# A change to a kernel

A Trainium2 kernel in raw Bass. Each change is traced through the code before it is run; then its result is given, and at the end why.

## The inputs

From the reference program:

~~~python
D_MODEL = 1024
BATCH = 1
SEQ = 512
DEPTH = 2
PLE_DIM = 256
EPS = 1e-6
BLOCK = 128
SB_HEADS = 8
SB_DIM = 64
SB_WIDTH = SB_HEADS * SB_DIM
HG_HEADS = 4
HG_DK = 128
HG_DV = 128
HG_QK = HG_HEADS * HG_DK
HG_V = HG_HEADS * HG_DV
HG_CHUNK = 64
AB_SPLITS = [SB_WIDTH] * 3 + [HG_QK] * 2 + [HG_V] * 2
AB_IN = sum(AB_SPLITS)
AB_OUT = SB_WIDTH + HG_V
SW_HEADS = 16
SW_KV_HEADS = 4
SW_DIM = 64
SW_GROUP = SW_HEADS // SW_KV_HEADS
WINDOW = 128
C_IN = (SW_HEADS + 2 * SW_KV_HEADS) * SW_DIM
C_OUT = SW_HEADS * SW_DIM
N_BUCKETS = 32
MAX_DISTANCE = 128
D_FF = 2816
CONV_W = 3
N_EVEN = (DEPTH + 1) // 2
N_ODD = DEPTH // 2
DEPTH_2 = 1
CHUNK = 64
Q_BLOCK = 128
DIFF_HEADS = 8
DIFF_DH = 64
DIFF_W = DIFF_HEADS * 2 * DIFF_DH
CH_HEADS = 8
CH_DH = 64
CH_W = CH_HEADS * CH_DH
CH_LEFT = 8
REL_CLIP = 128
PEER_HEADS = 8
PEER_NKEYS = 128
PEER_NEXP = PEER_NKEYS * PEER_NKEYS
PEER_DKEY = 128
PEER_TOPK = 16
PEER_BLOCK = 128
IN_COLS = sum(IN_SIZES)
_drawn_inputs = setup_inputs
def setup_inputs(seed=0):
    out = dict(first_inputs(seed))
    for name, value in second_inputs(seed + 1).items():
        if name != "x":
            out[name + "_2"] = value
    return out
def setup_inputs(seed=0):
    import zlib
    import numpy as np
    out = dict(_drawn_inputs(seed))
    spreads = {}
    factors = {'mix_norm': 3.307,
     'hg_out_norm': 5.742,
     'q_norm': 8.0,
     'k_norm': 8.0,
     'sinks': 8.0,
     'ffn_norm': 3.113,
     'ffn_conv_b': 3.078,
     'ple_norm': 8.0,
     'norm1_w_2': 6.333,
     'b_gate_2': 8.0,
     'diff_lq1_2': 8.0,
     'diff_lk1_2': 5.402,
     'diff_lq2_2': 4.599,
     'diff_lk2_2': 3.41,
     'diff_subln_w_2': 8.0,
     'chunk_rel_bias_2': 8.0,
     'norm2_w_2': 8.0,
     'peer_wq_2': 6.434,
     'peer_keys_2': 6.447,
     'peer_u_2': 7.09,
     'peer_v_2': 6.433,
     'final_norm_w_2': 2.782}
    for name, (base, spread) in spreads.items():
        noise = np.random.default_rng([zlib.crc32(name.encode()), seed]).standard_normal(out[name].shape)
        drawn = base * np.exp(spread * noise) if base else spread * noise
        out[name] = __import__('jax').numpy.asarray(drawn.astype(out[name].dtype))
    for name, factor in factors.items():
        out[name] = (out[name] * factor).astype(out[name].dtype)
    return out
~~~

## The kernel

This version passes the check below. Parts that the changes do not touch are left out, as marked.

~~~python
import math
from contextlib import ExitStack, contextmanager
import numpy as np
import concourse.bass as bass
import concourse.mybir as mybir
F32 = mybir.dt.float32
F32R = mybir.dt.float32r
U32 = mybir.dt.uint32
I32 = mybir.dt.int32
ACT = mybir.ActivationFunctionType
ALU = mybir.AluOpType
AX = mybir.AxisListType
P = 128
TOKENS = 512
BLOCKS = TOKENS // P
DENSE_BLOCKS = BLOCKS - 1
DENSE = DENSE_BLOCKS * P
D_MODEL = 1024
D_TILES = D_MODEL // P
EPS = 1e-6
RING = 2
UNROLL = 4
SLOT_TILES = 16
# ... lines 24 to 29 left out
SW_HEADS, SW_KV = 16, 4
# ... lines 31 to 35 left out
CH_HEADS, REL_CLIP = 8, 128
PEER_HEADS, PEER_KEYS, TOPK = 8, 128, 16
# ... lines 38 to 41 left out
BUCKET_ROWS = 2 * WINDOW + P - 1
# ... lines 43 to 88 left out
class Split:
# ... lines 90 to 93 left out
    def await_tile(self, eng, n):
        if self.tile_made is not None:
            eng.wait_ge(self.tile_made, n + 1)
# ... lines 97 to 102 left out
def cut(ap, start, size):
    return ap[:, bass.ds(start, size)]
# ... lines 105 to 121 left out
        last = k.nc.tensor.matmul(out, left[a], right[b], start=start and n == 0, stop=stop and n == 2,
                                  skip_group_check=True)
# ... lines 124 to 126 left out
class Core:
    def __init__(self, nc, ctx, dram):
        self.nc, self.ctx, self.dram = nc, ctx, dram
# ... lines 130 to 132 left out
        self.ring = ctx.enter_context(nc.sbuf_tensor("weights_split", [P, RING * 2 * SLOT], F32R))
# ... lines 134 to 139 left out
        self.raw_in = [self.sem(f"weights_raw_in_{i}") for i in range(RING)]
        self.high_made = self.sem("weights_high_made")
        self.weights_ready = [self.sem(f"weights_split_{i}") for i in range(RING)]
        self.weights_used = [self.sem(f"weights_used_{i}") for i in range(RING)]
# ... lines 144 to 150 left out
        self.counts, self.kept = {}, {}
        self.tiles = 0
        self.pointer = 0
    def sbuf(self, name, shape):
        return self.ctx.enter_context(self.nc.sbuf_tensor(name, shape, F32))
    @contextmanager
    def scope(self, at=None):
        before = self.pointer
# ... lines 159 to 162 left out
    def take(self, columns, dtype=F32):
        self.named += 1
        at = self.arena + self.pointer
        self.pointer += (4 * columns + 31) // 32 * 32
        return self.nc.alloc_sbuf_tensor_at(f"memory_{self.named}", [P, columns], dtype, offset=at)[:, :]
# ... lines 168 to 170 left out
        before = self.counts.get(name, 0)
        self.counts[name] = before + count
        return before
    def sem(self, name):
        if self.period is None:
            return self.ctx.enter_context(self.nc.semaphore(name))
        self.period_sems.append(self.period.enter_context(self.nc.semaphore(name)))
        return self.period_sems[-1]
    def lasting(self, name):
        if name not in self.kept:
            self.kept[name] = self.ctx.enter_context(self.nc.semaphore(name))
        return self.kept[name]
    def sem_from_one(self, name):
        self.from_one.append(self.sem(name))
        return self.from_one[-1]
    def plan(self, periods):
        stages, before = [], []
        for make in periods:
# ... lines 189 to 193 left out
            before.append((self.period, self.period_sems))
# ... lines 195 to 218 left out
    def hold(self, eng):
        eng.sem_inc(self.held, 1)
    @property
    def slots(self):
# ... lines 223 to 229 left out
    def slot_begins(self, pe, place, turn):
        pe.wait_ge(self.weights_ready[place], turn * PIECES + PIECES)
    def piece_begins(self, pe, place, turn, piece):
        pe.wait_ge(self.weights_ready[place], turn * PIECES + piece + 1)
    def release_previous(self, matmul, place):
        matmul.then_inc(self.weights_used[(place - 1) % RING], 1)
class Bank:
    def __init__(self, k, engine, event=None, index=None):
# ... lines 238 to 242 left out
        self.before = k.users.get(index)
# ... lines 244 to 252 left out
    def await_filled(self, eng):
        eng.wait_ge(self.k.filled, self.fill)
    def await_read(self, eng):
        eng.wait_ge(*self.free)
class Held:
    def __init__(self, k, index, free):
        self.memory, self.before, self.free = k.banks[:, index, :], k.users.get(index), free
# ... lines 260 to 270 left out
def weight(k, pe, tile):
    slot, n = tile // SLOT_TILES, tile % SLOT_TILES
# ... lines 273 to 279 left out
        begun, last = split_product(k, bank.memory, weight(k, pe, first + kk), operand(kk), kk == 0, kk == ktiles - 1)
# ... lines 281 to 300 left out
        k.nc.scalar.activation(self.out.high(n), h, ACT.Copy, scale=k.column(self.gain, n)).then_inc(k.x_high, 1)
# ... lines 302 to 353 left out
def load_embedding(k, layer, common):
    def scalar(act):
        act.dma_start(common.embedding.rearrange("p (c t) -> p c t", c=PLE_TILES),
                      k.dram["p"][layer]).then_inc(common.embedding_in, 16)
# ... lines 358 to 388 left out
def normed_heads(k, normed, tiles, evacuate, parts, width, value_of, meet=False):
# ... lines 390 to 397 left out
    group = SLOT_TILES // span
    def tensor(pe):
# ... lines 400 to 404 left out
        for part in range(parts):
            for k0 in range(0, D_TILES, group):
                slot = (value_first + (part * D_TILES + k0) * span) // SLOT_TILES
# ... lines 408 to 545 left out
def layer_embedding(k, layer, common, normed, after_norm):
# ... lines 547 to 549 left out
    before = layer * D_TILES
    gates = [k.take(512) for _ in range(2)]
# ... lines 552 to 570 left out
    def vector(dve):
# ... lines 572 to 577 left out
        for n in range(D_TILES):
# ... lines 579 to 585 left out
            v.tensor_tensor(embedding.memory, embedding.memory, gates[n % 2], ALU.mult).then_inc(mixed, 1)
# ... lines 587 to 591 left out
    def scalar(act):
# ... lines 593 to 597 left out
        for n in range(D_TILES):
# ... lines 599 to 602 left out
            a.activation(gates[n % 2], gate.memory, ACT.Sigmoid).then_inc(gated, 1)
# ... lines 604 to 610 left out
class BiasRows:
# ... lines 612 to 620 left out
    def load(self, act):
        k = self.k
        act.dma_start(self.buckets[0:BUCKETS + 1, :], k.dram["buckets"][0:BUCKETS + 1, :]).then_inc(self.loaded, 16)
        act.dma_start(self.table, k.dram["chunk_table"].unsqueeze(1).broadcast_to(
            [CH_HEADS, P // CH_HEADS, 2 * REL_CLIP + 1])).then_inc(self.loaded, 16)
# ... lines 626 to 652 left out
    def await_written(self, eng):
        eng.wait_ge(self.written, 16 * self.STORES)
# ... lines 655 to 657 left out
def opening_layer(k, common, hn, after_norm):
# ... lines 659 to 663 left out
    load, await_columns, await_input, await_consts = load_inputs(k)
    normed_first = first_norm(k, normed, await_columns, await_input, await_consts)
    rows = BiasRows(k)
    def units(count, dtype=F32):
# ... lines 668 to 715 left out
    for t, count in enumerate(counts):
# ... lines 717 to 764 left out
    def tensor(pe):
# ... lines 766 to 772 left out
        def products():
            for part in range(2):
                for k0 in range(0, D_TILES, 4):
                    slot = (value_first + (part * D_TILES + k0) * BLOCKS) // SLOT_TILES
# ... lines 777 to 1147 left out
    def scalar(act):
# ... lines 1149 to 1165 left out
        def copy_k(i):
# ... lines 1167 to 1169 left out
            a.activation(cut(k_turned, 0, 384), cut(cross_banks[use_of["turn", i, 0] % 2].memory, 0, 384),
# ... lines 1171 to 1258 left out
    def load_all(act):
        load(act)
        rows.load(act)
        act.dma_start(masks, k.dram["masks"]).then_inc(masks_in, 16)
    return [Stage(scalar=load_all, meet=False), normed_first, Stage(tensor, vector, scalar, meet=False)]
class Columns:
    def __init__(self, k, count):
        self.memory, self.at = k.take(count), 0
# ... lines 1267 to 1269 left out
def window_layer(k, common, normed, after_norm):
# ... lines 1271 to 1301 left out
    made.append(Bank(k, "vector"))
    sums.append(Bank(k, "scalar"))
    value_banks.append(Bank(k, "scalar"))
    sums.append(Bank(k, "scalar"))
# ... lines 1306 to 1309 left out
    for t in range(LAST + 1):
        if 2 <= t <= STEPS + 1:
            turn_uses["probs", t - 2] = len(turn_free)
            turn_free.append((copied, t - 1))
        if t % 4 == 0 and 2 <= t // 4 + 1 < PAIRS:
            turn_uses["sums", t // 4 + 1] = len(turn_free)
            turn_free.append((rooted, t // 4))
# ... lines 1317 to 1335 left out
    def tensor(pe):
# ... lines 1337 to 1346 left out
        def opening_values(b):
            value_banks[b].await_free(pe)
            slot = value_first // SLOT_TILES
            if b == 0:
                k.slot_begins(pe, slot % RING, slot // RING)
            for kk in range(D_TILES):
                at = (2 * (slot % RING)) * SLOT + kk * 256
# ... lines 1354 to 1356 left out
                if b == 0 and kk == 0:
                    k.release_previous(begun, slot % RING)
# ... lines 1359 to 1430 left out
        def partial(bank, tile, operand, kk):
            begun, done = split_product(k, bank.memory, weight(k, pe, tile), operand(kk), kk == 0, kk == D_TILES - 1)
            if tile % SLOT_TILES == 0:
                k.release_previous(begun, tile // SLOT_TILES % RING)
# ... lines 1435 to 1449 left out
        def advance(count):
            for _ in range(count):
# ... lines 1452 to 1466 left out
    def vector(dve):
        v = k.nc.vector
        def factor(tile, count):
            v.reciprocal(tile, tile).then_inc(inverted, 1)
            dve.wait_ge(inverted, count)
# ... lines 1472 to 1510 left out
        order = [("late", 0, 0), ("query", 2, 0), ("query", 2, 1), ("late", 0, 1)]
# ... lines 1512 to 1563 left out
    def scalar(act):
        a = k.nc.scalar
        def load_table(i):
            act.dma_start(cut(table, 2 * i * BAND, 2 * BAND).rearrange("p (h n) -> p h n", h=2)[:, :, 0:2 * P],
                          skewed(k.dram["window_rows"][2 * i:2 * i + 2], 2, BUCKET_ROWS, 256)).then_inc(table_in[min(i, 2)], 16)
# ... lines 1569 to 1643 left out
def branches(k, common, normed, after_norm):
# ... lines 1645 to 1672 left out
    gates = common.work[0:2]
# ... lines 1674 to 1699 left out
    for t in range(LAST + 1):
        if 1 <= t <= STEPS:
            for f in range(of_step(t - 1)):
                turn_uses[t - 1, f] = len(turn_free)
                turn_free.append((copied, turn_number(t - 1, f) + 1))
        if t >= 8 and t % 4 == 0:
# ... lines 1706 to 1708 left out
            turn_free.append((k.x_low, made))
# ... lines 1710 to 1714 left out
    last = [(Bank(k, "vector"), Bank(k, None, (gated_c, n + 1)), Bank(k, None, (k.x_low, merged.made_before + n + 1)))
            for n in range(D_TILES)]
# ... lines 1717 to 1734 left out
    def tensor(pe):
# ... lines 1736 to 1809 left out
        def partial(bank, first, operand, ktiles, kk):
            begun, done = split_product(k, bank.memory, weight(k, pe, first + kk), operand(kk), kk == 0,
                                        kk == ktiles - 1)
            if (first + kk) % SLOT_TILES == 0:
                k.release_previous(begun, (first + kk) // SLOT_TILES % RING)
# ... lines 1815 to 1817 left out
        def advance(count):
            for _ in range(count):
# ... lines 1820 to 1841 left out
    def vector(dve):
# ... lines 1843 to 1949 left out
        for n in range(D_TILES):
# ... lines 1951 to 1961 left out
            v.tensor_tensor(of_c.memory, of_c.memory, gates[n % 2], ALU.mult).then_inc(second_done, 1)
# ... lines 1963 to 1973 left out
    def scalar(act):
# ... lines 1975 to 1980 left out
        def load_table(pair):
# ... lines 1982 to 1985 left out
            act.dma_start(cut(table, pair % 2 * 1024, 1024).rearrange("p (h n) -> p h n", h=2),
                          skewed(k.dram["chunk_rows"][2 * pair:2 * pair + 2], 2, TOKENS + P - 1, TOKENS)
# ... lines 1988 to 2041 left out
        for n in range(D_TILES):
# ... lines 2043 to 2045 left out
            a.activation(gates[n % 2], last[n][1].memory, ACT.Sigmoid, bias=k.column("b_gate", 8 + n)).then_inc(gated_c, 1)
# ... lines 2047 to 2056 left out
def expert_layer(k, common, normed):
    SLOTS, UNITS = PEER_KEYS // 2, 2 * PEER_KEYS
    BATCH, DEPTH, PORTION, GROUP, GROUPS_KEPT = 4, 4, 32, 4, 3
    batches, per_portion, portions = DENSE // BATCH, PORTION // BATCH, DENSE // PORTION
    lists = 2 * PEER_HEADS
# ... lines 2062 to 2073 stand in the diff
        for (u0, c0), (u1, c1) in zip(marks, marks[1:]):
            if unit <= u1:
                return c0 + (c1 - c0) * (unit - u0) // (u1 - u0)
        return marks[-1][1]
    def share(total, n, count):
        return range(n * total // count, (n + 1) * total // count)
# ... lines 2080 to 2085 left out
    with k.scope(at=B_AT):
        queries = k.take(D_TILES * TOKENS)
        turned = k.take(3 * DENSE)
        buffers = [k.take(2 * DENSE) for _ in range(2)]
# ... lines 2090 to 2095 left out
    with k.scope(at=X_AT):
        staging = [k.take(PEER_KEYS * PORTION) for _ in range(2)]
    with k.scope(at=scratch_at):
        hots = [k.take(2 * BATCH * P) for _ in range(DEPTH)]
        expert_f, expert, share_of, hid, applied = (k.take(P) for _ in range(5))
        result_sums, deviation, rstd, spare = k.take(2 * BLOCKS), k.take(2 * BLOCKS), k.take(BLOCKS), k.take(8)
        gathered = [k.take(D_MODEL) for _ in range(2)]
        assert k.pointer <= HN_AT
    with k.scope(at=X_AT):
# ... lines 2105 to 2112 stand in the diff
    with k.scope(at=B_AT):
        of_block = [k.take(D_MODEL) for _ in range(BLOCKS)]
    with k.scope(at=HN_AT):
        parts = [k.take(D_MODEL) for _ in range(2 * BLOCKS)]
    with k.scope(at=HN_AT):
# ... lines 2118 to 2121 left out
    ALWAYS = list(range(len(gathered)))
    gathered += of_block[0:DENSE_BLOCKS]
    ASKED = ALWAYS + list(range(len(ALWAYS), len(gathered)))
    gathered += [parts[5], parts[6]]
    LATE = ALWAYS + [len(gathered) - 2, len(gathered) - 1]
# ... lines 2127 to 2129 left out
    TAIL_FREE = 2 * DOTS - 24
    residual = k.nc.alloc_sbuf_tensor_at("experts_residual", [P, D_MODEL], F32, offset=k.arena)[:, :]
    gated = [cut(x, 0, DENSE) for x in common.work[2:4]]
# ... lines 2133 to 2140 left out
        return g % 3 != 2
    def operand_high(n):
        return cut(operand, n * DENSE, DENSE)
    def operand_low(n):
        return cut(operand, (4 + n) * DENSE, DENSE)
# ... lines 2146 to 2152 stand in the diff
            homes.append(LATE[(i - TAIL_FREE) % len(LATE)])
    uses, before = [], []
    for i, home in enumerate(homes):
        uses.append(homes[:i + 1].count(home))
        before.append(max([j for j in range(i) if homes[j] == home], default=None))
    (keys_in, normalised, scored, copied, order, exp_in, exp_out, chosen_ready, turned_up, emptied, activated, hot,
     weighted, made, matrix_copied, iota_placed, multiplied, high_made, ready, used, out_filled, gain_in, result_summed,
     result_sized, result_rooted, result_inverted, result_made, unit_begun, unit_high, residual_turned, residual_kept,
     tokens_turned, indexed, eaten, weighed, applied_made, scaled) = (k.lasting("experts_" + s) for s in (
         "keys_in", "normalised", "scored", "scores_copied", "order", "to_exp", "exped", "chosen", "turned", "emptied",
         "activated", "hot", "weighted", "made", "matrix_copied", "iota_placed", "multiplied", "high_made", "ready",
# ... lines 2164 to 2166 left out
    hidden_written = [k.lasting(f"experts_hidden_written_{n}") for n in range(2)]
    stored = [k.lasting(f"experts_stored_{n}") for n in range(2)]
    group_in = [k.lasting(f"experts_group_in_{n}") for n in range(GROUPS_KEPT)]
# ... lines 2170 to 2173 left out
    for n in range(D_TILES):
        query_banks.append(Bank(k, "vector"))
        if n == 0:
            normed.reserve_sums()
    k.hidden_first = first_slot = k.take_slots(2 * SLOTS)
    score_banks = [Held(k, n, (matrix_copied, batches - 1 + n)) for n in range(2)]
    scratch_bank = Held(k, 2, (weighted, batches // 3))
    index_f, best_cols = cut(scratch_bank.memory, 0, lists * TOPK), cut(scratch_bank.memory, 256, PEER_HEADS * TOPK)
    ranks_row, iota = cut(scratch_bank.memory, 384, TOPK), cut(scratch_bank.memory, 384, P)
    shares = cut(scratch_bank.memory, 0, DENSE)
    index4 = index_f.rearrange("p (s h r) -> p h s r", h=PEER_HEADS, s=2)
    hidden_banks = [Bank(k, None, (activated, n + 1), index=3 + n % 3) for n in range(PEER_KEYS)]
    token_banks = [Held(k, 6 + n, (eaten, DOTS)) for n in range(2)]
    tokens = k.banks[:, 6:8, :].rearrange("p b n -> p (b n)")
    out_banks = [Held(k, n, None) for n in range(2 * DENSE_BLOCKS)]
    matrix_after = {n: list(share(batches, n - MATRIX_FIRST, MATRIX_COUNT))
                    for n in range(MATRIX_FIRST, MATRIX_FIRST + MATRIX_COUNT)}
    def unit_place(unit):
        slot = first_slot + unit // 2
        return slot % RING, slot // RING
    def by_vector(unit):
        return unit >= PEER_KEYS and unit % 2 == 1
    def halves(unit):
        place, half = unit_place(unit)[0], unit % 2 * D_MODEL
# ... lines 2198 to 2201 left out
    def unit_begins(pe, unit):
        place, turn = unit_place(unit)
        pe.wait_ge(k.weights_ready[place], turn * PIECES + (unit % 2 + 1) * PIECES // 2)
    def release_unit(matmul, unit):
        if unit == 0:
# ... lines 2207 to 2212 stand in the diff
            if r == 0 and s == 0:
                pe.wait_ge(keys_in, 16)
                query_banks[-1].await_read(pe)
                for bank in score_banks:
# ... lines 2217 to 2228 left out
        def turn_residual():
            for bank in token_banks:
                bank.await_free(pe)
            for n in range(D_TILES):
                last = mm(tokens[:, n * P:(n + 1) * P], cut(k.h, n * TOKENS + DENSE, P), k.const("ident"), start=True,
# ... lines 2234 to 2242 left out
        def hidden(n):
# ... lines 2244 to 2246 left out
            for kk in range(D_TILES):
                if n == 0:
                    hn.await_tile(pe, kk)
                begun, last = split_product(k, by_block(cut(bank.memory, 0, DENSE)),
# ... lines 2251 to 2264 left out
        def matrix(g):
            if by_scalar(g):
                pe.wait_ge(scaled, BATCH * sum(by_scalar(n) for n in range(g + 1)))
            else:
                pe.wait_ge(weighted, sum(not by_scalar(n) for n in range(g + 1)))
            if g >= 2:
                pe.wait_ge(matrix_copied, g - 1)
# ... lines 2272 to 2286 left out
        for n in range(PEER_KEYS):
# ... lines 2288 to 2294 left out
            hidden(n)
# ... lines 2296 to 2305 left out
        def apply(e, b, half):
            place = unit_place(PEER_KEYS + e)[0]
            values = [k.ring[:, (2 * place + side) * SLOT + e % 2 * D_MODEL:
                             (2 * place + side) * SLOT + (e % 2 + 1) * D_MODEL] for side in range(2)]
            return split_product(
                k, out_banks[2 * b + half].memory, [x[:, b * P:(b + 1) * P] for x in (operand_high(e % 4), operand_low(e % 4))],
                [w[:, half * 512:(half + 1) * 512] for w in values], False, e == PEER_KEYS - 1)
        for e in range(PEER_KEYS - 2):
            unit_begins(pe, PEER_KEYS + e)
            pe.wait_ge(ready, e + 1)
            for b in range(DENSE_BLOCKS):
                for half in range(2):
                    begun, last = apply(e, b, half)
                    if b == 0 and half == 0:
                        release_unit(begun, PEER_KEYS + e)
            last.then_inc(used, 1)
        for e in range(PEER_KEYS - 2, PEER_KEYS):
            unit_begins(pe, PEER_KEYS + e)
            pe.wait_ge(ready, e + 1)
        for b in range(DENSE_BLOCKS):
            for half in range(2):
                begun, _ = apply(PEER_KEYS - 2, b, half)
                if b == 0 and half == 0:
                    release_unit(begun, UNITS - 2)
                _, last = apply(PEER_KEYS - 1, b, half)
                last.then_inc(out_filled, 1)
    def sparse(dve, i):
        v = k.nc.vector
        j = i % DOTS
        row = gathered[homes[i]]
        dve.wait_ge(row_in[homes[i]], 16 * uses[i])
        if i == 0:
            dve.wait_ge(tokens_turned, 1)
        if i < DOTS:
            v.tensor_tensor_reduce(out=row, in0=row, in1=tokens, scale=1.0, scalar=0.0, op0=ALU.mult, op1=ALU.add,
                                   accum_out=cut(hid, j, 1)).then_inc(eaten, 1)
        else:
# ... lines 2343 to 2346 left out
            dve.wait_ge(eaten, i)
            v.scalar_tensor_tensor(out=tokens, in0=row, scalar=cut(applied, j, 1), in1=tokens if j else residual,
                                   op0=ALU.mult, op1=ALU.add).then_inc(eaten, 1)
    def vector(dve):
        v = k.nc.vector
        steps_done, sparse_done = [0], [0]
        def consume(count):
            for _ in range(count):
# ... lines 2355 to 2365 left out
        def route(r):
            step, left = [0], [IN_ROUTE[r]]
# ... lines 2368 to 2377 left out
            def ranked(count, width, values, spare, top, where):
                def of(memory, n, size):
                    return memory[:, n * size:(n + 1) * size]
                for n in range(count):
                    last = v.max(of(top, n, TOPK)[:, 0:8], of(values, n, width))
                then(last)
                for n in range(count):
# ... lines 2385 to 2387 left out
                for n in range(count):
                    last = v.max(of(top, n, TOPK)[:, 8:16], of(spare, n, width))
                then(last)
                for n in range(count):
# ... lines 2392 to 2422 left out
            if sparse_block:
                then(v.scalar_tensor_tensor(out=expert_f, in0=chosen[:, 0:P], scalar=float(PEER_KEYS),
# ... lines 2425 to 2435 left out
        def one_hot(g):
# ... lines 2437 to 2439 left out
            v.tensor_tensor(hots[g % DEPTH].rearrange("p (s t n) -> p s t n", s=2, t=BATCH),
                            iota.unsqueeze(1).unsqueeze(1).broadcast_to(both),
                            turned[:, 0:2 * DENSE].rearrange("p (s t) -> p s t", s=2)[
                                :, :, g * BATCH:(g + 1) * BATCH].unsqueeze(3).broadcast_to(both),
                            ALU.is_equal).then_inc(hot, 1)
        def weigh_rows(g):
            rows = cut(hots[g % DEPTH], 0, BATCH * P).rearrange("p (t n) -> p t n", t=BATCH)
            dve.wait_ge(hot, g + 1)
# ... lines 2448 to 2461 stand in the diff
            v.tensor_tensor(operand_low(e % 4), gated[e % 2], operand_high(e % 4).bitcast(F32),
                            ALU.subtract).then_inc(ready, 1)
        def value_low(unit):
            raw, high, low = halves(unit)
            place, turn = unit_place(unit)
            dve.wait_ge(k.weights_ready[place], turn * PIECES + PIECES // 2)
# ... lines 2468 to 2483 left out
        for g in range(batches):
            one_hot(g)
            consume(len(share(IN_MATRIX, g, batches)))
            if not by_scalar(g):
                weigh_rows(g)
        consume(BEFORE_GATES)
        for e in range(PEER_KEYS):
            gate(e)
            if e:
                gated_low(e - 1)
                if by_vector(PEER_KEYS + e - 1):
                    value_low(PEER_KEYS + e - 1)
            consume(max(0, planned(PEER_KEYS + e + 1) - sparse_done[0]))
        gated_low(PEER_KEYS - 1)
        if by_vector(UNITS - 1):
            value_low(UNITS - 1)
        consume(2 * DOTS - sparse_done[0])
# ... lines 2501 to 2515 left out
    def scalar(act):
        a = k.nc.scalar
        def unit_split(unit):
            place, turn = unit_place(unit)
            raw, high, _ = halves(unit)
            act.wait_ge(k.raw_in[place], 16 * turn + 16)
            if unit < 2 * RING:
                act.wait_ge(k.weights_used[place], turn + 1)
            else:
                act.wait_ge(unit_begun, unit - 2 * RING + 1)
# ... lines 2526 to 2538 left out
        def activate(n):
            bank, buffer = hidden_banks[n], buffers[n // 2 % 2]
            if n % 2 == 0 and n >= 4:
                act.wait_ge(hidden_written[n // 2 % 2], 16 * (n // 4))
# ... lines 2543 to 2549 stand in the diff
            b = ORDER[r]
            act.wait_ge(turned_up, r)
            for n in range(3):
                a.activation(cut(turned, n * DENSE + b * P, P), score_banks[0].memory[:, n * P:(n + 1) * P],
                             ACT.Copy).then_inc(emptied, 1)
        def copy_matrix(g):
            portion = g // per_portion
            if g % per_portion == 0 and portion >= 2:
                act.wait_ge(stored[portion % 2], 16 * (portion // 2))
            by_key = staging[portion % 2].rearrange("p (j t) -> p j t", t=PORTION)
            act.wait_ge(made, g + 1)
            at = g % per_portion * BATCH
            a.activation(by_key[:, :, at:at + BATCH],
                         score_banks[g % 2].memory.rearrange("p (n t) -> p n t", t=BATCH),
                         ACT.Copy).then_inc(matrix_copied, 1)
            if g % per_portion == per_portion - 1:
                act.wait_ge(matrix_copied, g + 1)
                act.dma_start(k.dram["routing"][portion].rearrange("p j t -> p (j t)"),
                              staging[portion % 2]).then_inc(stored[portion % 2], 16)
        def scale_rows(g):
            act.wait_ge(hot, g + 1)
# ... lines 2571 to 2584 stand in the diff
            act.wait_ge(normalised, n + 1)
            a.activation(hn_tile(0, n), by_block(common.work[n % 2]), ACT.Copy).then_inc(k.x_high, 1)
            if n == 5:
                unit_split(0)
                unit_split(1)
# ... lines 2590 to 2594 left out
        for n in range(PEER_KEYS):
            for r in range(1, BLOCKS):
                if n in (SCORE_AT[r], SCORE_AT[r] + 1):
                    copy_scores(r, n - SCORE_AT[r])
                if n == TURN_AT[r]:
                    empty_choices(r)
                    if r == BLOCKS - 1:
                        a.activation(iota, k.const("iota"), ACT.Copy).then_inc(iota_placed, 1)
                        act.wait_ge(emptied, 3 * DENSE_BLOCKS)
                        a.activation(shares, cut(turned, 2 * DENSE, DENSE), ACT.Copy).then_inc(iota_placed, 1)
            for r in range(BLOCKS):
# ... lines 2606 to 2616 stand in the diff
            if n + 2 * RING < PEER_KEYS + 3:
                unit_split(n + 2 * RING)
            for g in matrix_after.get(n + 1, ()):
# ... lines 2620 to 2628 stand in the diff
                act.wait_ge(eaten, max(i for i in range(2 * DOTS) if homes[i] > LATE[-1]) + 1)
                act.dma_start(gain_row, k.dram["final_row"]).then_inc(gain_in, 16)
            act.wait_ge(multiplied, e + 1)
            if e >= 4:
                act.wait_ge(used, e - 3)
            a.activation(operand_high(e % 4), gated[e % 2], ACT.Copy).then_inc(high_made, 1)
# ... lines 2635 to 2641 stand in the diff
                if n == 0:
                    act.wait_ge(eaten, 2 * DOTS)
                else:
                    act.wait_ge(out_filled, 2 * b + half + 1)
                a.activation(squares[half], k.banks[:, 2 * b + half, :], ACT.Square,
# ... lines 2647 to 2655 left out
    def send(act, n):
        b = ORDER[n]
        act.wait_ge(result_made, 2 * n + 2)
        act.dma_start(k.dram["out"][b * P:(b + 1) * P, :], results[n % 2]).then_inc(results_out[n % 2], 16)
    def pool_part(pool):
        issued = [0]
        def fetch(i):
            home = homes[i]
            if i == 0:
                pool.wait_ge(indexed, 1)
            if uses[i] == 1:
                if home == 2 or home in ASKED[len(ALWAYS):]:
                    pool.wait_ge(scored, 2 if home == 2 else 2 * (home - len(ALWAYS)) + 4)
# ... lines 2669 to 2672 left out
            if before[i] is not None:
                pool.wait_ge(eaten, before[i] + 1)
            table = k.dram["peer_u"] if i < DOTS else k.dram["peer_v"]
            j = i % DOTS
            k.nc.gpsimd.indirect_dma_start(
                gathered[home], None, table,
                bass.IndirectOffsetOnAxis(ap=expert[:, j:j + 1].bitcast(U32), axis=0)).then_inc(row_in[home], 16)
# ... lines 2680 to 2684 left out
        for unit in range(UNITS):
# ... lines 2686 to 2690 left out
            if unit < PEER_KEYS:
                ahead = 4 if unit < 32 else 5 if unit < 54 else 6
                goal = planned(unit - 3) + ahead if unit > 20 else 0
            else:
                goal = min(2 * DOTS, planned(unit) + 8)
            if unit < PEER_KEYS + 3:
                goal = min(goal, DOTS + len(ALWAYS))
# ... lines 2698 to 2700 left out
        while issued[0] < 2 * DOTS:
# ... lines 2702 to 2705 left out
    for r in range(BLOCKS):
        first_steps.append(first_steps[-1] + (21 if ORDER[r] == DENSE_BLOCKS else 20))
    return [Stage(tensor, vector, scalar)]
def load_inputs(k):
    columns_in, consts_in = k.lasting("columns_in"), k.lasting("consts_in")
    x_in = [k.lasting(f"x_in_{n}") for n in range(D_TILES // 2)]
    def load(act):
        act.dma_start(k.columns[:, :], k.dram["columns"]).then_inc(columns_in, 16)
        for n in range(D_TILES // 2):
            act.dma_start(k.h[:, n * 1024:(n + 1) * 1024], k.dram["x"][:, n * 1024:(n + 1) * 1024]).then_inc(x_in[n], 16)
        act.dma_start(k.consts[:, :], k.dram["consts"]).then_inc(consts_in, 16)
# ... lines 2717 to 2721 left out
    def await_consts(eng):
        eng.wait_ge(consts_in, 16)
    k.inputs_in = x_in
    return load, await_columns, await_tile, await_consts
def program(nc, dram):
    ctx = ExitStack()
    with ctx:
        k = Core(nc, ctx, dram)
# ... lines 2730 to 2749 left out
        def run(eng, which):
            met = 0
            for stage in stages:
                part = {"tensor": stage.tensor, "vector": stage.vector, "scalar": stage.scalar}[which]
                if part:
                    part(eng)
                if stage.meet:
                    eng.drain().then_inc(k.meetings, 1)
                    met += 1
                    eng.wait_ge(k.meetings, 3 * met)
        block = ctx.enter_context(nc.Block())
        @block.sync
        def _(sp):
            def load(place, slot, turn):
                if turn is not None:
                    sp.wait_ge(k.weights_ready[place], turn * PIECES)
                sp.dma_start(k.raw[:, place * SLOT:(place + 1) * SLOT],
                             dram["weights"][bass.ds(slot, 1)].rearrange("s p n -> (s p) n")
                             ).then_inc(k.raw_in[place], 16)
            for place in range(RING):
# ... lines 2770 to 2780 stand in the diff
                raw = k.raw[:, place * SLOT:(place + 1) * SLOT]
                high = k.ring[:, place * 2 * SLOT:place * 2 * SLOT + SLOT]
                low = k.ring[:, place * 2 * SLOT + SLOT:(place + 1) * 2 * SLOT]
                pool.wait_ge(k.raw_in[place], turn * 16 + 16)
                pool.wait_ge(k.weights_used[place], turn + 1)
# ... lines 2786 to 2789 left out
                def make_low(n):
                    pool.wait_ge(k.high_made, turn * (RING * PIECES) + (place * PIECES + n + 1))
# ... lines 2792 to 2799 left out
            with pool.Fori(0, k.hidden_first // RING) as turn:
                for place in range(RING):
                    split(place, turn)
            k.expert_pool(pool)
        @block.tensor
        def _(pe):
            for place in range(RING - 1):
# ... lines 2807 to 2815 left out
def weight_stream(a):
# ... lines 2817 to 2825 left out
    def alternating(gate, mix):
        both = [feature(w, t).reshape(D_TILES, t, P, P) for w, t in ((gate, D_TILES), (mix, PLE_TILES))]
        return np.concatenate(both, axis=1).reshape(-1, P, P)
# ... lines 2829 to 2847 left out
    qd, kd, vd, qc, kc, vc, gd, gc = np.split(w2, np.cumsum([1024] * 3 + [512] * 3 + [1024] * 2)[:-1], axis=1)
    def woven(*parts):
        return np.concatenate([feature(w, t).reshape(-1, t, P, P) for w, t in parts], axis=1).reshape(-1, P, P)
    tiles += [woven((qd[:, 0:512], 8), (kd[:, 0:512], 8))]
    tiles += [by_token(w) for w in (vd[:, 0:512], vd[:, 512:1024], vc)]
    tiles += [woven((qd[:, 512:1024], 8), (kd[:, 512:1024], 8)), woven((qc, 8), (kc, 8)), feature(gd, 8)]
    tiles += [woven((a["w_branch_diff_2"][0], 8), (gc, 8), (a["w_branch_chunk_2"][0], 4))]
# ... lines 2855 to 2860 stand in the diff
def column_array(a):
    def down(v):
        return v.reshape(-1, P).T
    def rows(v):
        return np.broadcast_to(v.reshape(1, -1), (P, v.size))
# ... lines 2866 to 2871 left out
    c["q_norm"], c["k_norm"] = (np.concatenate([a[n][0]] * 2)[:, None] for n in ("q_norm", "k_norm"))
    c["b_gate"], c["sinks"] = down(a["b_gate_2"][0]), rows(a["sinks"][0])
    c["lambdas"] = rows(np.concatenate([a[n][0] for n in ("diff_lq1_2", "diff_lk1_2", "diff_lq2_2", "diff_lk2_2")]))
    c["rel_bias"] = np.repeat(np.concatenate([a["rel_bias"], np.ones((P - BUCKETS, SW_HEADS), np.float32)]),
                              P // SW_HEADS, axis=1)
    out = np.concatenate([c[n] for n in COLUMN_WIDTHS], axis=1)
    assert out.shape == (P, COLUMN_N)
    return np.ascontiguousarray(out)
def feature_major(x, tiles):
    return np.ascontiguousarray(x.reshape(TOKENS, tiles, P).transpose(2, 1, 0)).reshape(P, tiles * TOKENS)
def host_arrays(a):
    keys = a["peer_keys_2"][0].transpose(1, 3, 0, 2).reshape(P, PEER_HEADS * PEER_KEYS)
    table = np.ascontiguousarray(a["chunk_rel_bias_2"][0][:, ::-1])
    resident, masks, buckets = constants()
    return {"x": feature_major(a["x"][0], D_TILES), "consts": resident, "masks": masks, "buckets": buckets, "columns": column_array(a),
            "weights": weight_stream(a), "final_row": np.ascontiguousarray(np.broadcast_to(a["final_norm_w_2"], (P, D_MODEL))),
            "peer_keys": np.ascontiguousarray(keys),
            "peer_u": np.ascontiguousarray(a["peer_u_2"][0]), "peer_v": np.ascontiguousarray(a["peer_v_2"][0]),
            "p": np.stack([feature_major(a["p"][i, 0], PLE_TILES).reshape(P, PLE_TILES, TOKENS) for i in range(2)]),
            "chunk_table": table}
def build(nc, shapes):
    dram = {n: nc.dram_tensor(f"in_{n}", s, F32, kind="ExternalInput").ap() for n, s in shapes.items()}
    dram["out"] = nc.dram_tensor("out_0", (TOKENS, D_MODEL), F32, kind="ExternalOutput").ap()
    dram["window_rows"] = nc.dram_tensor("window_rows", (SW_HEADS, P, BUCKET_ROWS), F32).ap()
    dram["chunk_rows"] = nc.dram_tensor("chunk_rows", (CH_HEADS, P, TOKENS + P - 1), F32).ap()
    dram["hidden"] = nc.dram_tensor("hidden", (PEER_KEYS // 2, P, 2 * DENSE), F32).ap()
    dram["routing"] = nc.dram_tensor("routing", (DENSE // 32, P, PEER_KEYS, 32), F32).ap()
    program(nc, dram)
def kernel(**inputs):
    import concourse.bacc as bacc
    from concourse.bass_utils import run_bass_kernel_spmd
    arrays = host_arrays({n: np.asarray(v) for n, v in inputs.items()})
# ... lines 2904 to 2908 left out
~~~

## The check

Each version is built for the chip and then run in the instruction-level simulator with its race detector on. The run must end, and the outputs must be finite and agree with the reference within bounds. A version can fail by a data race, a semaphore race, a deadlock, NaN or inf, wrong values, a read of memory that it has not written, or a refusal by the build. The simulator fills memory that was never written with NaN and refuses most reads of bytes that still belong to an earlier tile. The race detector takes semaphore waits and drains, with what follows from them, as order. Queue order serves between TensorE's matmuls and transposes, except in the row-tile case below; on another engine it does not order a compute instruction's write after an earlier compute instruction's read, whatever the distance. It also counts as data races, when nothing orders them, two engines on one PSUM bank and 32-partition quadrant, reads included; two matmuls from different row tiles of one tiling mode into one bank and quadrant; and two Pool instructions in which different Q7 cores both read or both write the same 16 partitions, the cores being counted from each operand's start partition. A wait on an engine's compute instruction covers its earlier compute instructions. Most reads of SBUF or PSUM bytes last written under another tensor's name are refused, padding included.

## Change 1, to the kernel above

~~~diff
--- before.py
+++ after.py
@@ -2062,12 +2062,11 @@
     ORDER = [DENSE_BLOCKS] + list(range(DENSE_BLOCKS))
     DOTS = P
     SCORE_AT, EXP_AT, TURN_AT = [0, 8, 27, 50], [15, 38, 60, 82], [None, 45, 67, 88]
-    MATRIX_FIRST, MATRIX_COUNT, LOAD_AT = 89, 34, 125
-    IN_ROUTE, IN_MATRIX, BEFORE_GATES = [0, 22, 22, 22], 50, 12
-    assert sum(IN_ROUTE) + IN_MATRIX + BEFORE_GATES == DOTS
+    MATRIX_FIRST, MATRIX_COUNT = 89, 34
+    IN_ROUTE, IN_MATRIX, BEFORE_GATES = [0, 22, 22, 22], 50, 8
     SPARSE_END = 123
     def planned(unit):
-        marks = [(19, 0), (42, 22), (64, 44), (86, 66), (122, 116), (PEER_KEYS, DOTS), (PEER_KEYS + 1, DOTS),
+        marks = [(19, 0), (42, 22), (64, 44), (86, 66), (122, 116), (PEER_KEYS, DOTS - 4), (PEER_KEYS + 2, DOTS), (PEER_KEYS + 3, DOTS),
                  (PEER_KEYS + SPARSE_END, 2 * DOTS)]
         if unit <= marks[0][0]:
             return 0
@@ -2105,8 +2104,8 @@
         gates, kept = [k.take(GROUP * DENSE) for _ in range(2)], [k.take(GROUP * DENSE) for _ in range(2)]
         assert k.pointer <= B_AT
     with k.scope(at=scratch_at):
-        gates.append(k.take(GROUP * DENSE))
-        kept.append(k.take(GROUP * DENSE))
+        gates.insert(1, k.take(GROUP * DENSE))
+        kept.insert(1, k.take(GROUP * DENSE))
         assert k.pointer <= scratch_at + 16 * KB
     with k.scope(at=B_AT):
         operand = k.take(2 * 4 * DENSE, F32R)
@@ -2146,7 +2145,7 @@
     homes = []
     for i in range(2 * DOTS):
         if i < DOTS:
-            homes.append(ASKED[i % (6 if i < 12 else 7 if i < 33 else 8)])
+            homes.append(ASKED[i % (6 if i < 12 else 7 if i < 33 else 8 if i < 112 else len(ALWAYS))])
         elif i < TAIL_FREE:
             homes.append(APPLIED[(i - DOTS) % len(APPLIED)])
         else:
@@ -2207,6 +2206,45 @@
             k.release_previous(matmul, unit_place(0)[0])
         else:
             matmul.then_inc(unit_begun, 1)
+    def keys_of(group):
+        return (group * GROUP + PEER_KEYS - GROUP) % PEER_KEYS
+    def load_gates(eng, group, count):
+        place, j = group % GROUPS_KEPT, keys_of(group)
+        eng.dma_start(cut(gates[place], 0, count * GROUP * PORTION).rearrange("p (c n) -> p c n", c=count),
+                      k.dram["routing"].rearrange("c p j t -> p c (j t)")[
+                          :, 0:count, j * PORTION:(j + GROUP) * PORTION]).then_inc(group_in[place], 16)
+    def load_last_portion(eng, group):
+        place, j, c = group % GROUPS_KEPT, keys_of(group), portions - 1
+        eng.dma_start(cut(gates[place], c * GROUP * PORTION, GROUP * PORTION),
+                      staging[c % 2][:, j * PORTION:(j + GROUP) * PORTION]).then_inc(group_in[place], 16)
+    def load_hidden(eng, group):
+        place, slot = group % GROUPS_KEPT, keys_of(group) // 2
+        eng.dma_start(kept[place].rearrange("p (s n) -> p s n", s=GROUP // 2),
+                      k.dram["hidden"].rearrange("s p n -> p s n")[
+                          :, slot:slot + GROUP // 2, :]).then_inc(group_in[place], 16)
+    def first_groups(sp, slot):
+        if slot == first_slot + SLOTS:
+            sp.wait_ge(stored[0], 16 * (portions // 2))
+            sp.wait_ge(stored[1], 16 * (portions // 2 - 1))
+            load_gates(sp, 0, portions - 1)
+            sp.wait_ge(matrix_copied, batches)
+            load_last_portion(sp, 0)
+        if slot == first_slot + SLOTS + 1:
+            load_gates(sp, 1, portions - 1)
+            load_last_portion(sp, 1)
+            for p in range(2):
+                sp.wait_ge(hidden_written[p], 16)
+            load_hidden(sp, 1)
+        if slot == first_slot + SLOTS + 3:
+            sp.wait_ge(stored[1], 16 * (portions // 2))
+            for place in range(2):
+                sp.wait_ge(group_in[place], first_loads[place])
+            load_gates(sp, 2, portions)
+            for p in range(2):
+                sp.wait_ge(hidden_written[p], 32)
+            load_hidden(sp, 2)
+    first_loads = [32, 48, 32]
+    k.after_load = first_groups
     def tensor(pe):
         mm = k.nc.tensor.matmul
         def score(r, s):
@@ -2448,14 +2486,21 @@
             v.tensor_tensor(rows, rows, cut(shares, g * BATCH, BATCH).unsqueeze(2).broadcast_to(three),
                             ALU.mult).then_inc(weighted, 1)
         def gate(e):
+            group = e // GROUP
+            place = group % GROUPS_KEPT
             if e % GROUP == 0:
-                dve.wait_ge(group_in[e // GROUP % GROUPS_KEPT], 32 * (e // GROUP // GROUPS_KEPT + 1))
+                dve.wait_ge(group_in[place], first_loads[place] + 32 * (group // GROUPS_KEPT))
             if e >= 2:
                 dve.wait_ge(ready, e - 1)
-            place = e // GROUP % GROUPS_KEPT
+            if group == 0:
+                n = PEER_KEYS - GROUP + e
+                dve.wait_ge(activated, n + 1)
+                hidden_part = cut(buffers[n // 2 % 2], n % 2 * DENSE, DENSE)
+            else:
+                hidden_part = cut(kept[place], e % GROUP * DENSE, DENSE)
             gate4 = gates[place].rearrange("p (c j t) -> p c j t", c=portions, j=GROUP)
             v.tensor_tensor(gated[e % 2].rearrange("p (c t) -> p c t", c=portions),
-                            cut(kept[place], e % GROUP * DENSE, DENSE).rearrange("p (c t) -> p c t", c=portions),
+                            hidden_part.rearrange("p (c t) -> p c t", c=portions),
                             gate4[:, :, e % GROUP, :], ALU.mult).then_inc(multiplied, 1)
         def gated_low(e):
             dve.wait_ge(high_made, e + 1)
@@ -2543,7 +2588,7 @@
             bank.await_filled(act)
             a.activation(buffer[:, n % 2 * DENSE:(n % 2 + 1) * DENSE], cut(bank.memory, 0, DENSE),
                          ACT.Gelu).then_inc(activated, 1)
-            if n % 2:
+            if n % 2 and n < PEER_KEYS - GROUP:
                 act.wait_ge(activated, n + 1)
                 act.dma_start(k.dram["hidden"][n // 2], buffer).then_inc(hidden_written[n // 2 % 2], 16)
         def empty_choices(r):
@@ -2571,14 +2616,6 @@
             for t in range(BATCH):
                 row = cut(hots[g % DEPTH], t * P, P)
                 a.activation(row, row, ACT.Copy, scale=cut(turned, 2 * DENSE + g * BATCH + t, 1)).then_inc(scaled, 1)
-        def load(group):
-            place = group % GROUPS_KEPT
-            act.dma_start(gates[place].rearrange("p (c n) -> p c n", c=portions),
-                          k.dram["routing"].rearrange("c p j t -> p c (j t)")[
-                              :, :, group * GROUP * PORTION:(group + 1) * GROUP * PORTION]).then_inc(group_in[place], 16)
-            act.dma_start(kept[place].rearrange("p (s n) -> p s n", s=GROUP // 2),
-                          k.dram["hidden"].rearrange("s p n -> p s n")[
-                              :, group * (GROUP // 2):(group + 1) * (GROUP // 2), :]).then_inc(group_in[place], 16)
         act.dma_start(key_table, k.dram["peer_keys"]).then_inc(keys_in, 16)
         normed.scalar_root(act)
         for n in range(D_TILES):
@@ -2606,11 +2643,6 @@
                 if n == EXP_AT[r]:
                     act.wait_ge(exp_in, r + 1)
                     a.activation(exped_s, shifted, ACT.Exp).then_inc(exp_out, 1)
-            if n == LOAD_AT:
-                for p in range(2):
-                    act.wait_ge(stored[p], 16 * (portions // 2))
-            if n >= LOAD_AT and n < LOAD_AT + GROUPS_KEPT:
-                load(n - LOAD_AT)
             activate(n)
             for g in matrix_after.get(n, ()):
                 copy_matrix(g)
@@ -2620,9 +2652,11 @@
                 if by_scalar(g):
                     scale_rows(g)
         for p in range(2):
-            act.wait_ge(hidden_written[p], 16 * (SLOTS // 2))
+            act.wait_ge(hidden_written[p], 16 * ((PEER_KEYS - GROUP) // 4))
         for e in range(PEER_KEYS):
             if e == 0:
+                act.wait_ge(eaten, max(i for i in range(DOTS) if homes[i] in ASKED[len(ALWAYS):]) + 1)
+            if e == 2:
                 act.wait_ge(eaten, DOTS)
                 a.activation(applied, hid, ACT.Gelu).then_inc(weighed, 1)
             if e == SPARSE_END:
@@ -2635,7 +2669,8 @@
             if e >= 3:
                 unit_split(PEER_KEYS + e)
             if e % GROUP == GROUP - 1 and e // GROUP + GROUPS_KEPT < PEER_KEYS // GROUP:
-                load(e // GROUP + GROUPS_KEPT)
+                load_gates(act, e // GROUP + GROUPS_KEPT, portions)
+                load_hidden(act, e // GROUP + GROUPS_KEPT)
         a.activation(spare[:, 0:1], k.const("eps"), ACT.Sqrt)
         for n, b in enumerate(ORDER):
             for half in range(2):
@@ -2770,11 +2805,13 @@
                 if place == 1:
                     sp.wait_ge(k.inputs_in[0], 16)
                 load(place, place, None)
-            with sp.Fori(1, k.slots // RING) as turn:
+            values_first = k.hidden_first + PEER_KEYS // 2
+            with sp.Fori(1, values_first // RING) as turn:
                 for place in range(RING):
                     load(place, turn * RING + place, turn)
-            for place in range(k.slots % RING):
-                load(place, k.slots - 1, k.slots // RING)
+            for slot in range(values_first, k.slots):
+                load(slot % RING, slot, slot // RING)
+                k.after_load(sp, slot)
         @block.gpsimd
         def _(pool):
             def split(place, turn):
@@ -2855,6 +2892,7 @@
     tiles += [feature(a["w_out_2"][0], 8), feature(a["peer_wq_2"][0], 8)]
     u = a["peer_u_2"][0].reshape(P, P, D_TILES, P).transpose(1, 2, 3, 0)
     v = a["peer_v_2"][0].reshape(P, P, D_TILES, P).transpose(1, 2, 0, 3)
+    v = np.roll(v, 4, axis=0)
     tiles += [u.reshape(-1, P, P), v.reshape(-1, P, P)]
     stream = np.concatenate(tiles)
     return np.ascontiguousarray(stream.reshape(-1, SLOT_TILES, P, P).transpose(0, 2, 1, 3)).reshape(-1, P, SLOT)
~~~

### Trace

1. Hunks in diff order.
 - Constants: `LOAD_AT` and the DOTS assert go, `BEFORE_GATES` is 8, and the `planned` marks move.
 - `gates`/`kept`: the scratch buffer becomes index 1 instead of 2.
 - `homes`: rows 112 to 127 use only `ALWAYS`.
 - New `keys_of`, `load_gates`, `load_last_portion`, `load_hidden`, `first_groups` and `first_loads`, touching `stored`, `matrix_copied`, `hidden_written`, `group_in`, `staging`, `gates` and `kept`.
 - `gate`: group 0 reads `buffers`, and the wait counts change.
 - `activate`: the stores of keys 124 to 127 go.
 - Scalar: `load` and its two `stored` waits go; the `eaten` wait splits over e=0 and e=2.
 - SP: value slots are unrolled with `k.after_load`.
 - Host: `np.roll(v, 4, axis=0)`.

2. Key order. `keys_of(0)` = 124, `keys_of(1)` = 0, `keys_of(2)` = 4. The roll gives new[0] = old[124] and new[4] = old[0], on the axis that is the second key, which is also axis 0 of `u`. Units and gates agree.

3. Counts. DENSE is 384, batches 96, portions 12, and a group's gates take 4*384 = 1536 columns. Place 0 gets two loads (32), place 1 three (48), place 2 two (32). Group 3 needs 32+32 = 64, and `load_gates` plus `load_hidden` on act bring it to 64. The last group on each place follows the same formula, so the counts hold.

4. Can SP block the ring? At slot first+64, SP waits `stored[0]` 96, `stored[1]` 80 and `matrix_copied` 96. The matrix copies end at n = 89+33 = 122. The first split needing slot first+65 is unit 130, at n=126 (`unit_split(n + 2 * RING)`). No cycle arises. Slot first+66 needs slot first+64 ready, which comes from `value_low(129)` at DVE e=2, inside group 0. Slot first+67 needs `value_low(131)` at e=4, whose `gate(4)` needs group 1, issued at slot first+65. Group 2 is issued after slot first+67, ahead of e=8. No deadlock shows here.

5. The loop bound `values_first // RING` covers all slots only if `hidden_first` is even. The pool's `Fori(0, k.hidden_first // RING)`, followed by units two to a slot, rests on the same evenness; the exact count is in left-out lines.

6. Group 0's hidden part: n = 124..127 uses `buffers[0]` then `buffers[1]`. `dve.wait_ge(activated, n + 1)` orders the reads. No store of those is needed. Stores per parity are 31, so the final wait 16*(124//4) = 496 matches. `activate(126)` waits 16*31 = 496, also met.

7. Operand against gathered rows: `of_block[0:3]` covers columns 0..3071 at B_AT, exactly `operand` (3072 columns). The last such row is i=111. DVE has consumed 66+50+8 = 124 rows before `gate(0)`, and act at e=0 waits `eaten` 112, so this is ordered. `planned(129)` = 126 and `planned(130)` = 128, so act's e=2 wait for 128 is met by the end of DVE's e=1. `planned(131)` stays 128, so DVE does not need `weighed` too early.

8. Memory of the group buffers. At X_AT, `staging[0]` holds columns 0..4095 and `staging[1]` 4096..8191. The second X_AT scope takes two gates, then two kept: 0..1535, 1536..3071, 3072..4607, 4608..6143. After `insert(1, ...)`: `gates[0]` is 0..1535, `kept[0]` is 3072..4607, `gates[2]` is 1536..3071, `kept[2]` is 4608..6143, and place 1 is scratch.

9. Place 1 lies over `hots[0..2]`. SP passed `matrix_copied` 96, which follows `made` 96, so PE has finished with the hots. This is ordered.

10. Group 0: `gates[0]` lies in `staging[0]`, whose last store is covered by `stored[0]` 96. `load_last_portion(0)` reads `staging[1]` columns 3968..4095 after `matrix_copied` 96 and writes 1408..1535, beside the other load's 0..1407. The wait `stored[1]` 80 cannot be filled by portion 11, since `copy_matrix` waits 80 before writing that portion. Complete and ordered.

11. Group 2: `kept[2]` lies in `staging[1]`. SP waits `stored[1]` 96 and `group_in` 32 and 48 first. Both the portion 11 store and both last-portion reads are done. Ordered.

12. Group 3 goes to place 0, issued by act at e=3: `load_hidden(act, e // GROUP + GROUPS_KEPT)`. It writes `kept[0]`, columns 3072..4607. Its last 512 columns, 4096..4607, are `staging[1]` columns 0..511. What still reads those? The store of portion 11 reads all of `staging[1]`, and `load_last_portion(sp, 1)` reads `staging[1]` columns 0..127 (j = 0).

13. Does act at e=3 know that either read ended? Its waits are `multiplied` 4, `used` none (e<4), `eaten` 128, `hidden_written` 496, and in `unit_split(131)` `raw_in` for slot first+65 and `unit_begun` 128. `multiplied` 4 follows gates 0..3, which waited `group_in[0]` 32 only; `group_in[1]` 48 is first awaited by DVE in `gate(4)`. SP issued the slot first+65 load before group 1's loads, so `raw_in` says nothing of them. PE's `unit_begun` 128 follows `ready` 1 and weights.

14. For the store, the only waits on `stored[1]` reaching 96 are SP's, after the slot first+67 load. That load needs `value_low(131)`, thus act's e=3 split; act waits for nothing after it before `load_hidden`. SP's earlier wait was only 80. The removed `LOAD_AT` block held `act.wait_ge(stored[p], 16 * (portions // 2))`, which had covered this overlap. Act issued the store itself, but the Trainium skill's DMA page says completion is not FIFO per issuing engine and that two DMAs through one engine are not ordered; only the completion semaphore orders them.

15. The `staging[0]` part of `kept[0]` (3072..4095) is fine: `stored[0]` 96 reaches act through SP, `group_in[0]`, DVE and `multiplied`. Only the `staging[1]` part lacks a chain. Left-out pool and split lines could hold other waits, but none printed concerns `stored[1]`.

16. Weighing. Ordering, counts, roll and deadlock checks hold. The remaining fault is the DMA write of `kept[0]` for group 3 over 2048 bytes per partition of `staging[1]`, unordered after the portion 11 store and after group 1's last-portion read. Timing would probably leave the values right, but a detector that goes by semaphores should report it. The forecast is a data race.

Verdict before the run: it fails with a data race (chance of passing: 17 in 100).

### Result

The version failed with a data race.

~~~text
RaceCondition: Single-core race (core 0)
WRITE(memory_182_230) without proper synchronization with prior op READ(memory_164_212) that updates experts_group_in_1 to 32, but this WRITE only waited on experts_group_in_1 >= 0 since its last clear or decrement (16 increments before that are not counted). Both are SDMA packets (numbered per (queue, engine) ring, over the whole run, in the order their producers registered them): prior is packets on HWDGE queue of SP (qSPDynamicHW) engines 0,1,2,3,4,5,6,7,8,9,10,11,12,13,14,15 (#213 on engine 0); current is packets on HWDGE queue of Activation (qActDynamicHW) engines 0,1,2,3,4,5,6,7,8,9,10,1 [cut]
Prior Instruction I-294 :  SP DMACopy out=[dt.float32@memory_184_232_set+1408:[[1536, 128], [1, 128]]] in=[dt.float32@memory_164_212_set:[[4096, 128], [1, 128]]] queue=qSPDynamicHW mode=Copy oob_is_err=True cce_op=AluOpType.bypass single_packet=False ant_dge_precooked=False  update:S[experts_group_in_1]+=16
Current Instruction I-27853 : ACT DMACopy out=[dt.float32@memory_182_230_set:[[1536, 128], [768, 2], [1, 768]]] in=[dt.float32@hidden_set+393216:[[768, 128], [98304, 2], [1, 768]]] queue=qActDynamicHW mode=Copy oob_is_err=True cce_op=AluOpType.bypass single_packet=False ant_dge_precooked=True  update:S[experts_group_in_0]+=16
~~~

## Trying a fix

Steps 12 to 14 found this. Prior I-294 is `load_last_portion(sp, 1)` reading `staging[1]`, memory_164, raising `experts_group_in_1` to 32. Current I-27853 is act's `load_hidden` for group 3 (393216 = 4*98304) into `kept[0]`, memory_182. Act needs `group_in[1]` 48 and `stored[1]` 96.

~~~diff
--- before.py
+++ after.py
@@ -2670,4 +2670,7 @@
                 unit_split(PEER_KEYS + e)
             if e % GROUP == GROUP - 1 and e // GROUP + GROUPS_KEPT < PEER_KEYS // GROUP:
+                if e == GROUP - 1:
+                    act.wait_ge(stored[1], 16 * (portions // 2))
+                    act.wait_ge(group_in[1], first_loads[1])
                 load_gates(act, e // GROUP + GROUPS_KEPT, portions)
                 load_hidden(act, e // GROUP + GROUPS_KEPT)
~~~

Before group 3's loads, act now sees all three group 1 loads done (48) and portion 11 stored (96), so both reads of `staging[1]` precede the write. SP issues group 1 right after the slot first+65 load, which act's e=3 split already needs, so no cycle arises. Later increments of `group_in[1]` come from act after the wait. The main risk is a second race in later groups or in the left-out fetch lines, which the early stop hid. Chance of passing: 83 in 100.

The patched version passed the check.

The run confirms that the waits close the reported race with no new one or deadlock; the patched version was not run on a chip. It cures the fault and may add more order than needed: the message names `group_in[1]` alone. That act "needs" `stored[1]` 96 is more than the message shows, and the hindsight below tells why its `hidden_written` wait already covers that store. Act gives up issuing group 3's `load_gates` before group 1's loads land. The `group_in[1]` wait could stand just before `load_hidden`, whose write raced.

## Why change 1 failed

The deciding rule comes from the DMA page of the Trainium skill: the SP and Activation queues are separate rings that interleave, with no order between them, so a write from one after a read from the other needs a chain of waits that shows the read has ended, most plainly one that starts at the read's completion semaphore.

Before the change no transfer copied from `staging` into a gate buffer. Each group's gates came from `routing`, after act's own waits on both `stored` semaphores.

A chip could be harmed too: a late read would put hidden values into group 1's last gate portion, though timing probably makes that rare (not run).

The trace in hindsight. The trace's forecast of a data race was right. Steps 12 and 13 decided it, and the message confirms their pair.

Step 14's second fault, the portion 11 store, is not confirmed: the message does not name it, and the patched version orders it along with the first. Its "only the completion semaphore orders them" is too strong. Within one queue of one DMA engine, a later packet's write comes after an earlier packet's read, and the store and the later write share the Activation queue. That alone says nothing of packets on different engines, nor of group 3's `load_gates` reading from `routing` what the store wrote. Both are covered by a wait that step 13 lists and does not follow up: `hidden_written` 496, which act passes before e=0. The last store that `hidden_written[1]` counts is that of keys 122 and 123, issued at n=123 on the same queue after the portion 11 store of n=122. Both stores have 128 partitions and so run on all 16 engines, and a DMA's semaphore increment on an engine lands only after that engine's earlier writes. So the portion 11 store had ended, and steps 14 and 16 are wrong to call it unordered. Step 5 rests on the unseen parity of `hidden_first`; the pass gives no sign of trouble there.

To carry over. When a load gets a new source buffer, or its destination overlaps one by placement, find which engine awaits that load's semaphore and check that the engine issuing the next overlapping write inherits that wait before it issues.
